# A change to a kernel

A Trainium2 kernel in Tile. Each change is traced through the code before it is run; then its result is given, and at the end why.

## The inputs

From the reference program:

~~~python
D_MODEL = 2048
BATCH = 1
SEQ = 256
DEPTH = 2
N_MIXERS = 2
GLA_HEADS = 4
GLA_DK = D_MODEL // 2
GLA_DV = D_MODEL
GLA_DK_HEAD = GLA_DK // GLA_HEADS
GLA_DV_HEAD = GLA_DV // GLA_HEADS
GLA_RANK = 16
GLA_TAU = 16.0
GLA_CHUNK = 64
FOX_HEADS = 16
FOX_HEAD_DIM = D_MODEL // FOX_HEADS
FOX_Q_BLOCK = 128
D_FF = 5632
CONV_WIDTH = 3
NORM_EPS = 1e-6
MOD_SCALE = 0.1
kernel_name = "hybrid_gla_fox_convffn_adaln"
_drawn_inputs = setup_inputs
def setup_inputs(seed: int = 0) -> dict:
    key = jax.random.key(seed)
    ks = jax.random.split(key, 24)
    n_gla = (DEPTH + 1) // 2
    n_fox = DEPTH // 2
    f32 = jnp.float32
    def w(k, shape, fan_in, scale=1.0):
        return (scale * fan_in ** -0.5) * jax.random.normal(k, shape, f32)
    def gain(k, shape):
        return 1.0 + 0.05 * jax.random.normal(k, shape, f32)
    gla_in = 2 * GLA_DK + 2 * GLA_DV + GLA_RANK
    fox_in = 4 * D_MODEL + FOX_HEADS
    return {
        "x": jax.random.normal(ks[0], (BATCH, SEQ, D_MODEL), f32),
        "c": jax.random.normal(ks[1], (BATCH, D_MODEL), f32),
        "w_mod": w(ks[2], (DEPTH, D_MODEL, 6 * D_MODEL), D_MODEL, MOD_SCALE),
        "b_mod": 0.02 * jax.random.normal(ks[3], (DEPTH, 6 * D_MODEL), f32),
        "norm_mix": gain(ks[4], (DEPTH, D_MODEL)),
        "norm_ffn": gain(ks[5], (DEPTH, D_MODEL)),
        "gla_w_in": w(ks[6], (n_gla, D_MODEL, gla_in), D_MODEL),
        "gla_w_gate": w(ks[7], (n_gla, GLA_RANK, GLA_DK), GLA_RANK),
        "gla_b_gate": 0.1 * jax.random.normal(ks[8], (n_gla, GLA_DK), f32),
        "gla_norm": gain(ks[9], (n_gla, GLA_DV)),
        "gla_w_out": w(ks[10], (n_gla, GLA_DV, D_MODEL), GLA_DV),
        "fox_w_in": w(ks[11], (n_fox, D_MODEL, fox_in), D_MODEL),
        "fox_b_f": 3.0 + 0.5 * jax.random.normal(ks[12], (n_fox, FOX_HEADS), f32),
        "fox_q_norm": gain(ks[13], (n_fox, FOX_HEAD_DIM)),
        "fox_k_norm": gain(ks[14], (n_fox, FOX_HEAD_DIM)),
        "fox_w_out": w(ks[15], (n_fox, D_MODEL, D_MODEL), D_MODEL),
        "ffn_w_up": w(ks[16], (DEPTH, D_MODEL, 2 * D_FF), D_MODEL),
        "ffn_conv_w": w(ks[17], (DEPTH, CONV_WIDTH, 2 * D_FF), CONV_WIDTH),
        "ffn_conv_b": 0.02 * jax.random.normal(ks[18], (DEPTH, 2 * D_FF), f32),
        "ffn_w_down": w(ks[19], (DEPTH, D_FF, D_MODEL), D_FF),
        "norm_final": gain(ks[20], (D_MODEL,)),
    }
def setup_inputs(seed=0):
    import zlib
    import numpy as np
    out = dict(_drawn_inputs(seed))
    spreads = {}
    factors = {'fox_q_norm': 8.0, 'fox_k_norm': 8.0, 'ffn_conv_b': 3.043}
    for name, (base, spread) in spreads.items():
        noise = np.random.default_rng([zlib.crc32(name.encode()), seed]).standard_normal(out[name].shape)
        drawn = base * np.exp(spread * noise) if base else spread * noise
        out[name] = __import__('jax').numpy.asarray(drawn.astype(out[name].dtype))
    for name, factor in factors.items():
        out[name] = (out[name] * factor).astype(out[name].dtype)
    return out
~~~

## The kernel

This version passes the check below. Parts that the changes do not touch are left out, as marked.

~~~python
from collections import deque
from contextlib import ExitStack
import concourse.bass as bass
import concourse.tile as tile
from concourse import mybir
from concourse.masks import make_identity
from concourse._compat import with_exitstack
F32 = mybir.dt.float32
F32R = mybir.dt.float32r
BF16 = mybir.dt.bfloat16
I32 = mybir.dt.int32
AF = mybir.ActivationFunctionType
# ... lines 13 to 15 left out
P = 128
D = 2048
T = 256
TT = T // P
KT = D // P
# ... lines 21 to 23 left out
RANK = 16
CH = 64
GH = 4
FH = 16
SECT = {"sh_m": 0, "sc_m": 1, "g_m": 2, "sh_f": 3, "sc_f": 4, "g_f": 5}
RING = 8
LOOK = 6
AHEAD = 3
WIDE = 4
SLOAD = 100
STAGE = 3
# ... lines 35 to 38 left out
HEAD = 4
# ... lines 40 to 50 left out
PS = (6, 2)
GP0 = 0.9
GP1 = 1.2
NTS = 4
DEFER = True
N5 = 5
MARKS = (4, 9, 16)
# ... lines 58 to 70 stand in the diff
def kernel_body(
    ctx: ExitStack,
    tc: tile.TileContext,
    x, c, w_mod, b_mod, norm_mix, norm_ffn,
    gla_w_in, gla_w_gate, gla_b_gate, gla_norm, gla_w_out,
    fox_w_in, fox_b_f, fox_q_norm, fox_k_norm, fox_w_out,
    ffn_w_up, ffn_conv_w, ffn_conv_b, ffn_w_down, norm_final,
    out,
):
    nc = tc.nc
    const = ctx.enter_context(tc.tile_pool(name="const", bufs=1))
    ring = ctx.enter_context(tc.tile_pool(name="ring", bufs=RING))
    big = ctx.enter_context(tc.tile_pool(name="big", bufs=NBIG))
    accp = ctx.enter_context(tc.tile_pool(name="accp", bufs=2))
    split = ctx.enter_context(tc.tile_pool(name="split", bufs=AHEAD + 1))
    tmp = ctx.enter_context(tc.tile_pool(name="tmp", bufs=2))
    psA = ctx.enter_context(tc.tile_pool(name="psA", bufs=PS[0], space=PSUM))
    psM = ctx.enter_context(tc.tile_pool(name="psM", bufs=PS[1], space=PSUM)) if PS[1] else psA
    cnt = [0]
    order = {"v": None, "f": None, "w": None}
    def nm(s):
        cnt[0] += 1
        return f"{s}_{cnt[0]}"
    def bigt(shape, s="big"):
        return big.tile(shape, F32, tag="s8", name=nm(s))
    def ringt(shape, s="w"):
        return ring.tile(shape, F32, tag="w", name=nm(s))
    def t2(s="t2"):
        return tmp.tile([P, 512], F32, tag="t2", bufs=T2, name=nm(s))
    def t23(s="t2"):
# ... lines 101 to 111 stand in the diff
                order["f"] = None
            order["c"] = nc.scalar.copy(out=hi, in_=src).ins
        with ExitStack() as es:
            if after is not None:
                es.enter_context(tc.issue_after(after))
            order["v"] = nc.vector.tensor_tensor(out=lo, in0=src, in1=hi.bitcast(F32), op=ALU.subtract).ins
        return hi, lo
    def misc():
        return psM.tile([P, 512], F32, tag="m" if PS[1] else "a", name=nm("pm"))
# ... lines 121 to 130 left out
    fill = const.tile([P, 512], BF16, name="fill")
    nc.vector.memset(fill, 1.0)
    epsc = const.tile([P, 1], F32, name="epsc")
# ... lines 134 to 149 left out
    for key, src, cnt_r in (
        ("nmix", norm_mix.rearrange("l (r p) -> (l r) p", p=P), 2 * KT),
        ("nffn", norm_ffn.rearrange("l (r p) -> (l r) p", p=P), 2 * KT),
        ("nfin", norm_final.rearrange("(r p) -> r p", p=P), KT),
        ("gnorm", gla_norm.rearrange("l (r p) -> (l r) p", p=P), KT),
        ("qn", fox_q_norm, 1),
# ... lines 156 to 170 left out
    nc.scalar.activation(cth, craw, AF.Tanh, scale=0.5)
# ... lines 172 to 194 left out
    def load_conv():
        cr = ringt([P, 8, P], "crow")
        nc.sync.dma_start(out=cr[:R88, 0:6, :], in_=ffn_conv_w.rearrange("l t (r p) -> r (l t) p", p=P))
        nc.sync.dma_start(out=cr[:R88, 6:8, :], in_=ffn_conv_b.rearrange("l (r p) -> r l p", p=P))
        def turn(j0):
            def f():
                pc = misc()
                for j in range(4):
# ... lines 203 to 209 stand in the diff
    deferred = []
    resting = deque()
    fin = {}
    startup = {"last": None, "left": SLOAD}
    def sync_load(out, in_):
        with ExitStack() as es:
            if startup["left"] > 0 and startup["last"] is not None:
# ... lines 217 to 219 left out
    def mod_tasks(l, key, f0=0, fn=D, wide=False, defer=False, turn=False):
# ... lines 221 to 225 left out
        def chunk(c0, kt, st):
            def load():
                st[kt] = bigt([P, per, width], "wm") if wide else ringt([P, per, width], "wm")
                src = w_mod[l, kt * P:(kt + per) * P, s * D + c0:s * D + c0 + width]
# ... lines 230 to 254 left out
            def finish():
                m0, mn = c0 // P, width // P
                if defer:
                    pt = psA.tile([P, 512], F32, tag="a", name=nm("pt"))
# ... lines 259 to 261 left out
                    red = pt
                elif turn:
                    red = tmp.tile([P, 8], F32, tag="red", name=nm("red"))
                else:
                    pt = misc()
                    nc.tensor.matmul(pt[:, :4 * mn], quad, st["r"][:, :4 * mn], start=True, stop=True)
                for q0 in range(0, mn if turn else 0, 4):
                    pt = misc()
                    for m in range(min(4, mn - q0)):
                        nc.tensor.transpose(pt[:, m * P:(m + 1) * P], st["a"][:, (q0 + m) * P:(q0 + m + 1) * P],
                                            ident)
                    for m in range(min(4, mn - q0)):
                        blk = pt[:, m * P:(m + 1) * P]
# ... lines 275 to 283 stand in the diff
                                                op=ALU.add)
                if key[:2] == "sc":
                    gsrc = r0["nmix" if key == "sc_m" else "nffn"] + l * KT + m0
                    nc.vector.scalar_tensor_tensor(out=dst, in0=dst, scalar=1.0, in1=vec[:, gsrc:gsrc + mn],
                                                   op0=ALU.add, op1=ALU.mult)
                elif key[0] == "g":
                    nc.vector.tensor_scalar_add(dst, dst, 1.0)
            return load, f
        tasks = []
        for c0 in range(f0, f0 + fn, width):
            st = {}
# ... lines 295 to 297 left out
    def queue(*tasks):
        for t_ in tasks:
            bg.extend(t_)
    def modcol(l, key, m):
        return mod[:, l * 6 + SECT[key], m:m + 1]
    side = deque()
    pace = {"bg": 0.0, "acc": 0.0, "side": 0.0, "sacc": 0.0}
# ... lines 305 to 368 left out
    def bcast_cols(cols, sign=1.0):
# ... lines 370 to 376 left out
    xT = const.tile([P, KT, T], F32, name="xT")
    def fetch_x():
        xs = [bigt([P, D], "xtok") for _ in range(TT)]
        for tt in range(TT):
            nc.sync.dma_start(out=xs[tt], in_=x[0, tt * P:(tt + 1) * P, :])
        return xs
    def load_x(xs, between):
# ... lines 384 to 391 left out
        half_sum()
        with tc.issue_after(between()):
            token_sum(ss["t"][:, 0, :], True, True)
    ss = {}
    def stat(m, end=False):
        if m == 0:
            ss["t"] = tmp.tile([P, 2, T], F32, tag="ss", bufs=1, name=nm("ss"))
# ... lines 399 to 421 stand in the diff
        if first:
            ss["p"] = misc()
        if not fin:
            order["s"] = nc.tensor.matmul(ss["p"][:, :T], onesD, sq, start=first, stop=last, skip_group_check=True).ins
            return
        for tt in range(TT):
            order["s"] = nc.tensor.matmul(ss["p"][:, tt:tt + 1], sq[:, tt * P:(tt + 1) * P], onesD[:, 0:1],
                                          start=(first and tt == 0), stop=(last and tt == 1),
                                          skip_group_check=True).ins
    def table_root(q, src, scale):
        v = tmp.tile([P, 16], F32, tag="rs_v", name=nm("rv"))[:, :4]
        nc.vector.tensor_scalar(out=v, in0=src, scalar1=scale, scalar2=None, op0=ALU.mult)
        root_step(q, v, tmp.tile([P, 16], F32, tag="rs_t", name=nm("rt"))[:, :4])
    def token_rstd(q, n_):
# ... lines 436 to 444 stand in the diff
            top = nk - 1 if block is None else min(b for b in (*block, nk) if b > k) - 1
            while len(made) <= min(k + ahead, top):
                made.append(make(len(made)))
            return made[k]
# ... lines 449 to 492 stand in the diff
        st = {}
        def make(k):
            if k % 4 == 0:
                st["t"] = big.tile([P, 2, 4, T], F32R, tag="s8", name=nm("op"))
            if k % 2 == 0:
                hi, lo = st["t"][:, 0, k % 4:k % 4 + 2, :], st["t"][:, 1, k % 4:k % 4 + 2, :]
                src = tiles[k // 8][:, k % 8:k % 8 + 2, :]
                nc.scalar.copy(out=hi, in_=src)
                nc.vector.tensor_tensor(out=lo, in0=src, in1=hi.bitcast(F32), op=ALU.subtract)
# ... lines 502 to 508 stand in the diff
    gate = {"n": 0}
    fetched = {"load": 0, "split": 0, "use": 0}
    raws, splits = deque(), deque()
    def next_w(kt, cols, hold=None):
        i = fetched["use"]
        assert plan[i][1] == kt and plan[i][3] == tuple(cols), (plan[i][1:], kt, cols)
        fetched["use"] += 1
        run, look = AHEAD if hold is None else hold, LOOK
        if i < STAGE:
            run, look = min(run, STAGE - i), 1
        elif i < NEAR:
# ... lines 520 to 528 stand in the diff
                o = 0
                for c0, cn in cols_:
                    if nk_ == 1:
                        sync_load(wt[:, o:o + cn], w_[kt_ * P:(kt_ + 1) * P, c0:c0 + cn])
                        o += cn
                    else:
                        sync_load(wt[:, :nk_ * cn].rearrange("p (k r) -> p k r", r=cn),
                                  w_[kt_ * P:(kt_ + nk_) * P, c0:c0 + cn].rearrange("(k p) r -> p k r", p=P))
# ... lines 537 to 542 stand in the diff
                    gate["n"] -= 1
                    es.enter_context(tc.issue_after(gate["early"] if gate["n"] > 0 else gate["late"][0]))
                    after = gate["late"][1]
                splits.append(split_w(*raws.popleft(), after))
            fetched["split"] += 1
    def banks():
        return [psA.tile([P, 2, T], F32, tag="a", name=nm("pa")) for _ in range(4)]
# ... lines 550 to 553 left out
    def stream_a(kts, cols, rhs, done=None, base=None):
        ps = banks()
        held = []
        preload([p.rearrange("p j t -> p (j t)") for p in ps], base)
        def mms(m, k, wh, wl, rh, rl, n_=None):
            first, last = base is None and k == kts[0], k == kts[-1]
            ms = slice(m * P, (m + 1) * P)
            o = ps[m // 2][:, m % 2, :]
            for i, (w_, r_) in enumerate(((wh, rh), (wh, rl), (wl, rh))):
                if n_ is None or n_ == i:
# ... lines 564 to 578 stand in the diff
            wh, wl = next_w(k, cols, kts[-1] - k + 1 if tail else None)
            if tail:
                held.append((k, wh, wl, rh, rl))
                continue
# ... lines 583 to 590 stand in the diff
                    for args in held:
                        for m in range(4):
                            mms(m, *args)
                while k == kts[1] and held:
                    args = held.pop(0)
# ... lines 596 to 603 stand in the diff
            tick()
        if done is not None:
            split_to(min(fetched["use"] + 1, len(plan)))
            if len(deferred) > 1:
# ... lines 608 to 635 stand in the diff
                held.clear()
            tick()
        return ps
    def narrow(kts, c0, nn, lhs):
        pa = misc()
        lhs(kts[0])
        nh, nl = next_w(kts[0], [(c0, nn)])
        for k in kts:
            lh, ll = lhs(k)
            cs = slice((k - kts[0]) * nn, (k - kts[0]) * nn + P)
            first, last = k == kts[0], k == kts[-1]
            nc.tensor.matmul(pa[:, :T], nh[:, cs], lh, start=first, stop=False)
            nc.tensor.matmul(pa[:, :T], nh[:, cs], ll, start=False, stop=False)
# ... lines 649 to 667 stand in the diff
    ALL = list(range(KT))
    def log_sigmoid(dst, z, e, bias=None):
        nc.scalar.activation(e, z, AF.Abs)
        nc.scalar.activation(e, e, AF.Exp, scale=-1.0)
        nc.scalar.activation(e, e, AF.Ln, bias=1.0)
        nc.vector.scalar_tensor_tensor(out=dst, in0=z, scalar=0.0, in1=e, op0=ALU.min, op1=ALU.subtract)
    def gla(l, h):
        parts = {}
        pieces = [("a", 6144), ("q", 0), ("k", 1024), ("v0", 2048), ("v1", 3072), ("r0", 4096), ("r1", 5120)]
        def piece(key, kts, c0):
            if key == "a":
                return narrow(kts, c0, RANK, h)
            base = parts.get(key)
# ... lines 681 to 683 left out
        def fold(key, ps):
            if key == "a":
                if key not in parts:
                    parts[key] = tmp.tile([RANK + 1, 3 * P], F32, tag="k1", bufs=1, name="aT")
# ... lines 688 to 702 left out
        for n_ in range(len(BLOCKS) - 1):
            run(ORDERS[n_], ALL[STARTS[n_]:STARTS[n_ + 1]])
        kts = ALL[STARTS[-2]:]
        return kts, pieces, piece, fold, parts
    def gla_rest(l, kts, pieces, piece, fold, parts):
# ... lines 708 to 717 left out
            def f():
                pz = misc()
                nc.tensor.matmul(pz, aT[:, tt * P:(tt + 1) * P], wg[:, hf * 512:(hf + 1) * 512],
                                 start=True, stop=True)
                nc.scalar.copy(out=la[:, tt, hf * 512:(hf + 1) * 512], in_=pz)
# ... lines 723 to 730 left out
            def f():
                pb = misc()
                pb3 = pb.rearrange("p (j t) -> p j t", j=2)
                for j in range(2):
                    for tt in range(TT):
                        nc.tensor.matmul(pb3[:, j, tt * P:(tt + 1) * P], la[:, tt, (f0 + j) * P:(f0 + j + 1) * P],
                                         mgla, start=True, stop=True)
                nc.scalar.activation(eb[:, f0:f0 + 2, :], pb3, AF.Exp)
                nc.scalar.activation(enb[:, f0:f0 + 2, :], pb3, AF.Exp, scale=-1.0)
                bs = t23("bs")
                nc.scalar.copy(out=bs, in_=pb3)
                for j in range(2):
                    b3 = bs[:, j, :192].rearrange("p (n c) -> p n c", c=CH)
                    e3 = ee[:, f0 + j, :].rearrange("p (n c) -> p n c", c=CH)
                    nc.vector.tensor_tensor(out=e3, in0=b3[:, :, CH - 1:CH].to_broadcast([P, 3, CH]), in1=b3,
                                            op=ALU.subtract)
                nc.scalar.activation(ee[:, f0:f0 + 2, :], ee[:, f0:f0 + 2, :], AF.Exp)
            return f
        for tt in range(TT):
# ... lines 750 to 752 left out
        for f0 in range(0, 8, 2):
# ... lines 754 to 762 left out
            def f():
                fs = slice(f0, f0 + 4)
                nc.vector.scalar_tensor_tensor(out=qd[:, fs, :], in0=qd[:, fs, :], scalar=1.0 / 16.0,
                                               in1=eb[:, fs, :], op0=ALU.mult, op1=ALU.mult)
                dec1 = eb[:, fs, 127:128].to_broadcast([P, 4, CH])
                dec2 = eb[:, fs, 191:192].to_broadcast([P, 4, CH])
                nc.vector.tensor_tensor(out=q23[:, fs, 0:64], in0=qd[:, fs, 128:192], in1=dec1, op=ALU.mult)
                nc.vector.tensor_tensor(out=q23[:, fs, 64:128], in0=qd[:, fs, 192:256], in1=dec2, op=ALU.mult)
                nc.vector.tensor_tensor(out=q23[:, fs, 128:192], in0=q23[:, fs, 64:128], in1=dec1, op=ALU.mult)
# ... lines 772 to 777 left out
            def f():
                fs = slice(f0, f0 + 4)
                nc.vector.tensor_tensor(out=kend[:, fs, :], in0=kinv[:, fs, :192], in1=ee[:, fs, :], op=ALU.mult)
                nc.vector.tensor_tensor(out=kinv[:, fs, :], in0=kinv[:, fs, :], in1=enb[:, fs, :], op=ALU.mult)
# ... lines 782 to 847 left out
            def f():
                pb = bcast_cols([grs[:, 2 * hd:2 * hd + 1], grs[:, 2 * hd + 1:2 * hd + 2]])
                m = hd * 4
                o = oT[m // 8][:, m % 8:m % 8 + 4, :]
                nc.vector.tensor_tensor(out=o, in0=o, in1=pb[:, :T].rearrange("p (o t) -> p o t", o=1)
                                        .to_broadcast([P, 4, T]), op=ALU.mult)
# ... lines 854 to 861 left out
        def open_gate(g, b):
            def f():
                r_ = parts["r%d" % g][:, b, :]
                th = t2("th")
                nc.scalar.activation(th, r_, AF.Silu)
                o = oT[g][:, 2 * b:2 * b + 2, :].rearrange("p j t -> p (j t)")
                nc.vector.tensor_tensor(out=o, in0=o, in1=th, op=ALU.mult)
# ... lines 869 to 873 left out
        side.extend(open_gate(0, b) for b in range(4))
        side.extend((normalise(2), normalise(3)))
        side.append(lambda: rhs(0))
        fold("r1", piece("r1", kts, off["r1"]))
        drain_side()
        side.extend(open_gate(1, b) for b in range(4))
        pace["side"], pace["sacc"] = 1.0, 0.0
# ... lines 881 to 891 stand in the diff
        def cums():
            pl = misc()
            for tt in range(TT):
                nc.tensor.transpose(pl[:, tt * FH:(tt + 1) * FH], lf[:, tt * P:(tt + 1) * P], ident[:FH, :FH])
            nc.vector.memset(ltok, 0.0)
            for c0 in (0, 32):
# ... lines 898 to 903 left out
            pn = misc()
            nc.tensor.matmul(pn[:H2, 0:P], ltok[:, 0, :], tri, start=True, stop=True)
            nc.tensor.matmul(pn[:H2, P:T], ltok[:, 0, :], ones, start=True, stop=False)
            nc.tensor.matmul(pn[:H2, P:T], ltok[:, 1, :], tri, start=False, stop=True)
            for cs, src in ((slice(0, P), pn[:H2, 0:P]), (slice(P, 3 * P), pn[:H2, 0:T])):
                nc.scalar.activation(nhl[:, cs], src, AF.Copy, scale=-1.0)
# ... lines 910 to 920 stand in the diff
                    nc.scalar.copy(out=dst, in_=ps[tt * 2 + hf])
        qT = [bigt([P, 8, T], "qT") for _ in range(2)]
        kT = [bigt([P, 8, T], "kT") for _ in range(2)]
        oT = [bigt([P, 8, T], "oTf") for _ in range(2)]
        def qk_group(c0, gain, dst):
            ps = stream_b(ALL, c0, h)
# ... lines 927 to 934 left out
            for b in range(4):
                sq = t2("sqq")
# ... lines 937 to 942 left out
                def f():
                    pt = misc().rearrange("p (j t) -> p j t", j=2)
                    for j in range(2):
                        hh = hp * 2 + j
                        for tt in range(TT):
                            blk = (tt * 2 + hh // 4) * 4 + hh % 4
                            nc.vector.tensor_scalar(out=tok4[:, blk, :], in0=tok4[:, blk, :],
                                                    scalar1=rs[:, blk:blk + 1], scalar2=None, op0=ALU.mult)
                            nc.tensor.transpose(pt[:, j, tt * P:(tt + 1) * P], tok4[:, blk, :], ident)
                    nc.scalar.activation(dst[:, hp * 2:hp * 2 + 2, :], pt, AF.Identity, scale=gain)
# ... lines 953 to 987 left out
        def turn(hd):
            def f():
                s = pts.pop(hd)
                p_ = misc()
                for b in range(3):
                    nc.tensor.transpose(p_[:, b * P:(b + 1) * P], s[:, b * P:(b + 1) * P], ident)
                pts[hd] = t2("pt")[:, :3 * P]
                nc.scalar.copy(out=pts[hd], in_=p_[:, :3 * P])
            return f
        def apply(hd):
            def f():
                pt = pts.pop(hd)
                po = misc()
                nc.tensor.matmul(po[:, 0:T], vt[0][:, hd * P:(hd + 1) * P], pt[:, 0:T], start=True, stop=False)
                nc.tensor.matmul(po[:, P:T], vt[1][:, hd * P:(hd + 1) * P], pt[:, T:3 * P], start=False, stop=True)
                nc.scalar.activation(oT[hd // 8][:, hd % 8, :], po[:, :T], AF.Copy, scale=0.5)
# ... lines 1004 to 1020 left out
            def f():
                o = oT[g][:, 2 * b:2 * b + 2, :]
                nc.vector.scalar_tensor_tensor(out=o, in0=th, scalar=1.0, in1=o, op0=ALU.add, op1=ALU.mult)
# ... lines 1024 to 1041 left out
    def ffn(l, h, first_blocks):
# ... lines 1043 to 1052 left out
            def f():
                y = conv(u, m)
                nc.scalar.activation(u, y, AF.Silu)
            return f
        def val(u, m, sg):
            def f():
                y = conv(u, FT + m)
                nc.vector.tensor_tensor(out=act[m // 8][:, m % 8, :], in0=sg, in1=y, op=ALU.mult)
            return f
        def drain_psum(ps, u=None):
# ... lines 1063 to 1072 left out
        if n_first:
# ... lines 1074 to 1077 left out
            for c0 in groups[:n_first]:
                us[c0] = drain_psum(stream_a(kts, [(c0, 1024)], h))
            rest = ALL[len(kts):]
        for gi, c0 in enumerate(groups):
            if gi < n_first:
                drain_psum(stream_a(rest, [(c0, 1024)], h, base=us[c0].rearrange("p (b j) t -> p b (j t)", j=2)),
                           us[c0])
            else:
                if n_first and gi == n_first:
                    after()
                us[c0] = drain_psum(stream_a(ALL, [(c0, 1024)], h))
# ... lines 1089 to 1095 left out
        u = drain_psum(stream_a(ALL, [(5 * 1024, 512), (DFF + 5 * 1024, 512)], h))
# ... lines 1097 to 1106 left out
    def transpose_out(m, n_):
        for tt in range(TT):
            pt = misc()
            for j in range(n_):
                nc.tensor.transpose(pt[:, j * P:(j + 1) * P], xT[:, m + j, tt * P:(tt + 1) * P], ident)
            cs = slice(m * P, (m + n_) * P)
            nc.vector.tensor_tensor(out=fin["o"][tt][:, cs], in0=pt[:, :n_ * P], in1=fin["g"][:, cs], op=ALU.mult)
    def plan_ffn(l):
# ... lines 1115 to 1119 left out
        for c0 in groups[:n_first]:
            plan_stream(w, ALL[:8], [(c0, 1024)])
        for gi, c0 in enumerate(groups):
            plan_stream(w, ALL[8:] if gi < n_first else ALL, [(c0, 1024)])
        plan_stream(w, ALL, [(5 * 1024, 512), (DFF + 5 * 1024, 512)])
        for g in range(2):
            plan_stream(ffn_w_down[l], range(FT), [(g * 1024, 1024)])
# ... lines 1127 to 1133 stand in the diff
            plan.append((gla_w_in[0], kts[0], len(kts), ((6144, RANK),), False))
        else:
            plan_stream(gla_w_in[0], kts, [(gla_cols[key], 1024)], key[0] == "v")
    for n_, k0 in enumerate(STARTS[:-1]):
        for key in ORDERS[n_]:
            plan_piece(key, ALL[k0:STARTS[n_ + 1]])
# ... lines 1140 to 1147 stand in the diff
    plan_ffn(1)
    early = {}
    def early_load(key, f0, j):
        early[key, f0, j] = wt = bigt([P, 4, HEAD * P], "wm")
        c0 = SECT[key] * D + f0 * P
        src = w_mod[0, 4 * j * P:(4 * j + 4) * P, c0:c0 + HEAD * P]
        sync_load(wt, src.rearrange("(k p) m -> p k m", p=P))
    def early_sum(key, f0, j):
        wt = early.pop((key, f0, j))
        if j == 0:
            early[key, f0] = psA.tile([P, 512], F32, tag="a", name=nm("pe"))
        for g in range(4):
            mm = nc.tensor.matmul(early[key, f0][32 * g:32 * g + 32, :], cz[:, 4 * j + g, :], wt[:, g, :],
                                  start=(j == 0), stop=(j == 3), skip_group_check=True)
        return mm.ins
    def early_finish(key, f0):
        rows_ = t2("er")
        order["f"] = nc.scalar.copy(out=rows_, in_=early.pop((key, f0))).ins
        pt = misc()
# ... lines 1167 to 1169 left out
        dst = mod[:, SECT[key], f0:f0 + HEAD]
        b0 = SECT[key] * KT + f0
# ... lines 1172 to 1176 left out
    todo = [(key, 0, j) for key in ("sc_m", "sh_m") for j in range(4)]
    xs = fetch_x()
    for args in todo[:WIDE]:
# ... lines 1180 to 1189 left out
    for i, args in enumerate(todo):
# ... lines 1191 to 1204 left out
    def staged_h(m):
# ... lines 1206 to 1216 left out
            pace["bg"], pace["acc"] = len(bg + pending) / float(6 * BLOCKS[1] - EASE[1]), 0.0
        if m in need:
            while steps_done[0] < need[m]:
                bg_step()
            flush_resting(True)
        return first_h(m)
    h = lazy(staged_h, KT, 2, MARKS)
    args = gla(0, h)
    queue(mod_tasks(0, "g_m", turn=True))
    queue(mod_tasks(0, "sc_f", 0, 1024, turn=True))
    queue(mod_tasks(0, "sh_f", 0, 1024, defer=True))
    pace["bg"] = BG0
    gla_rest(0, *args)
    drain_bg()
    load_conv()
    nc.sync.dma_start(out=bfc, in_=fox_b_f.rearrange("o r -> r o"))
# ... lines 1233 to 1238 stand in the diff
        queue_halves(1, "m")
        pace["bg"] = SLOW
    ffn(0, lazy(make_h(0, "f"), KT, 2, (8,)), (ALL[:8], between, lambda: set_pace(N2)))
    drain_bg()
# ... lines 1243 to 1252 stand in the diff
    token_rstd(rs, 2)
    last = [psA.tile([P, 512], F32, tag="a", name=nm("po")) for _ in range(TT)]
    for m in range(KT - 4, KT):
        for tt in range(TT):
            with tc.issue_after(order["s"]):
                nc.tensor.transpose(last[tt][:, (m % 4) * P:(m % 4 + 1) * P], xT[:, m, tt * P:(tt + 1) * P], ident)
    for m in range(0, KT, 4):
        cs = slice(m * P, (m + 4) * P)
        for tt in range(TT):
            dst = fin["o"][tt][:, cs]
# ... lines 1263 to 1281 left out
    arrays, args = {}, []
# ... lines 1283 to 1286 left out
    for i, (shape, dtype) in enumerate(_OUTS):
# ... lines 1288 to 1293 left out
~~~

## The check

Each version is built for the chip and then run in the instruction-level simulator with its race detector on. The run must end, and the outputs must be finite and agree with the reference within bounds. A version can fail by a data race, a semaphore race, a deadlock, NaN or inf, wrong values, a read of memory that it has not written, or a refusal by the build. The simulator fills memory that was never written with NaN and refuses most reads of bytes that still belong to an earlier tile. Tile gives a tile its slot at its first write; tiles of one tag take their slots in the order in which the code first writes them, while other ready work may be reordered; a deadlock over slots is found when the kernel is built.

## Change 1, to the kernel above

~~~diff
--- before.py
+++ after.py
@@ -58,13 +58,15 @@
 EASE = (4, 5)
 EARLY = 3
 BG0, BG1 = 0.95, 1.0
-N1, N2, N3, N4 = 26, 151, 152, 156
+N1, N2, N3, N4 = 26, 151, 150, 154
 WAIT = 6
 FP = (1.0, 1.2)
 CONV_PACE = 0.7
 ORDERED = ("v",)
 NBIG = 12
-FILL = (8, 16)
+FILL = (0, 7)
+FIRST_ORDER = (0, 2, 1)
+GATE_AT = 5
 HELD = (16, 48)
 WCOLS = 1024 + 64
 @with_exitstack
@@ -101,11 +103,18 @@
         return t2(s).rearrange("p (j t) -> p j t", j=2)
     def t1(s="t1"):
         return tmp.tile([P, T], F32, tag="t1", bufs=T1, name=nm(s))
-    def split_w(src, moving, after=None):
-        n_ = src.shape[-1]
+    def split_pair(n_, moving):
         o1, o2 = (0, 0) if moving else HELD
         hi = split.tile([P, WCOLS], F32R, tag="wh", name=nm("wh"))[:, o1:o1 + n_]
         lo = split.tile([P, WCOLS], F32R, tag="wl", name=nm("wl"))[:, o2:o2 + n_]
+        return hi, lo
+    def split_w(src, moving, after=None):
+        n_ = src.shape[-1]
+        if n_ < 512 and not moving and n_ > 256:
+            st = big.tile([P, 2, 512], F32R, tag="s8", name=nm("nw"))
+            hi, lo = st[:, 0, :n_], st[:, 1, :n_]
+        else:
+            hi, lo = split_pair(n_, moving)
         with ExitStack() as es:
             if order["f"] is not None:
                 es.enter_context(tc.issue_after(order["f"]))
@@ -203,7 +212,7 @@
                     nc.tensor.transpose(pc[:, j * R88:(j + 1) * R88], cr[:R88, j0 + j, :], ident[:R88, :R88])
                 nc.vector.tensor_copy(out=cw[:, j0:j0 + 4, :], in_=pc[:, :4 * R88].rearrange("p (j r) -> p j r", j=4))
             return f
-        side.extend((turn(0), turn(4)))
+        side.extend([lambda: None] * 9 + [turn(0), lambda: None, turn(4)])
     bfc = const.tile([FH, 1], F32, name="bfc")
     mod = const.tile([P, 12, KT], F32, name="mod")
     bg = deque()
@@ -275,9 +284,14 @@
                         nc.scalar.activation(blk, blk, AF.Copy, accum_out=red[:, q0 + m:q0 + m + 1])
                 dst = mod[:, l * 6 + s, m0:m0 + mn]
                 b0 = l * 96 + s * KT + m0
+                if defer:
+                    return lambda: into(dst, red, m0, mn, b0)
+                into(dst, red if turn else pt, m0, mn, b0)
+            def into(dst, red, m0, mn, b0):
                 if defer or turn:
                     nc.vector.tensor_tensor(out=dst, in0=red[:, :mn], in1=bm[:, b0:b0 + mn], op=ALU.add)
                 else:
+                    pt = red
                     for r in range(4):
                         rs_ = slice(32 * r, 32 * r + 32)
                         nc.vector.tensor_tensor(out=dst[rs_, :], in0=pt[rs_, r:4 * mn:4], in1=bm[rs_, b0:b0 + mn],
@@ -399,23 +413,26 @@
             nc.scalar.activation(ss["t"], xT[:, 0:2, :], AF.Square)
             return
         sq = t23("sq")
-        if end and m == KT - 2:
-            for j in range(2):
-                order["a"] = nc.scalar.activation(sq[:, j, :], xT[:, m + j, :], AF.Square).ins
-                token_sum(sq[:, j, :], False, j == 1)
-            return
         order["a"] = nc.scalar.activation(sq, xT[:, m:m + 2, :], AF.Square).ins
         if end and m == KT - NTS - 2:
             warm = tmp.tile([P, 1], F32, tag="warm", bufs=1, name=nm("warm"))
             nc.scalar.activation(warm, sq[:, 0, 0:1], AF.Abs_reciprocal_sqrt, bias=epsc)
-        if end and m >= KT - NTS:
-            if m == KT - NTS:
-                half_sum()
-                token_sum(ss["t"][:, 0, :], True, False)
-            for j in range(2):
-                token_sum(sq[:, j, :], False, False)
+        if end and m == KT - NTS:
+            half_sum()
+            nc.vector.tensor_tensor(out=sq[:, 0, :], in0=sq[:, 0, :], in1=sq[:, 1, :], op=ALU.add)
+            ss["todo"] = [ss["t"][:, 0, :], sq[:, 0, :]]
         else:
             nc.vector.tensor_tensor(out=ss["t"], in0=ss["t"], in1=sq, op=ALU.add)
+    def last_stat(m):
+        if m % 2 == 0:
+            ss["q"] = t23("sq")
+        sq = ss["q"][:, m % 2, :]
+        order["a"] = nc.scalar.activation(sq, xT[:, m, :], AF.Square).ins
+        ss["todo"].append(sq)
+        if m == KT - 1:
+            with tc.issue_after(order["m"]):
+                for i, sq in enumerate(ss["todo"]):
+                    token_sum(sq, i == 0, i == len(ss["todo"]) - 1)
     def half_sum():
         nc.vector.tensor_tensor(out=ss["t"][:, 0, :], in0=ss["t"][:, 0, :], in1=ss["t"][:, 1, :], op=ALU.add)
     def token_sum(sq, first, last):
@@ -436,9 +453,11 @@
         root_step(q, ss["p"][:, :n_], t1("ra")[:, :n_])
     def root_step(q, src, t):
         order["r"] = nc.scalar.activation(q, src, AF.Abs_reciprocal_sqrt, bias=epsc).ins
+        refine(q, src, t)
+    def refine(q, src, t):
         nc.vector.scalar_tensor_tensor(out=t, in0=src, scalar=EPS, in1=q, op0=ALU.add, op1=ALU.mult)
         nc.vector.scalar_tensor_tensor(out=t, in0=t, scalar=-0.5, in1=q, op0=ALU.mult, op1=ALU.mult)
-        nc.vector.scalar_tensor_tensor(out=q, in0=t, scalar=1.5, in1=q, op0=ALU.add, op1=ALU.mult)
+        return nc.vector.scalar_tensor_tensor(out=q, in0=t, scalar=1.5, in1=q, op0=ALU.add, op1=ALU.mult).ins
     def lazy(make, nk, ahead, block=None):
         made = []
         def get(k, ahead=ahead):
@@ -449,44 +468,94 @@
         return get
     def make_h(l, kind):
         rb = tmp.tile([P, T + 48], F32, tag="rb", bufs=1, name=nm("rb"))[:, :T]
-        token_rstd(rb, T)
-        with tc.issue_after(order["s"]):
-            n_fill = (FILL[0] if deferred else FILL[1]) if (l, kind) != (0, "m") else 0
-            while deferred:
-                deferred.pop(0)()
-            if n_fill:
-                pw = misc()
-                for _ in range(n_fill):
-                    nc.tensor.matmul(pw, fill[:, :P], fill, start=True, stop=True)
         st = {}
+        lead = (l, kind) != (0, "m")
         starts = {(0, "m"): STARTS, (0, "f"): (0, 8)}.get((l, kind), (0,))
+        def cols(m):
+            return modcol(l, "sc_" + kind, m), modcol(l, "sh_" + kind, m)
+        def first_part(m, on_act):
+            t = t1("hn")
+            sc, sh = cols(m)
+            ins = nc.vector.tensor_tensor(out=t, in0=xT[:, m, :], in1=rb, op=ALU.mult).ins
+            hi = st["t"][:, 0, m, :]
+            if on_act:
+                return nc.scalar.activation(hi, t, AF.Identity, scale=sc, bias=sh).ins, ins
+            with tc.issue_after(ins):
+                return nc.vector.tensor_scalar(out=hi, in0=t, scalar1=sc, scalar2=sh, op0=ALU.mult, op1=ALU.add).ins
+        def begin():
+            st["t"] = big.tile([P, 2, 4, T], F32R, tag="s8", name=nm("h"))
+            src, (hi, lo), half = second_split()
+            with tc.issue_after(order["a"]):
+                cast = half(0)[0]
+            order["u"] = order["v"]
+            src_p = ss["p"][:, :T]
+            with tc.issue_after(cast):
+                root = nc.scalar.activation(rb, src_p, AF.Abs_reciprocal_sqrt, bias=epsc).ins
+            with tc.issue_after(order["u"]):
+                edge = first_part(0, False)
+            with tc.issue_after(root):
+                cast = nc.scalar.copy(out=hi[:, 512:], in_=src[:, 512:]).ins
+            with tc.issue_after(edge):
+                with tc.issue_after(cast):
+                    st["hot"], edge = first_part(1, True)
+            with tc.issue_after(edge):
+                refine(rb, src_p, t1("ra"))
+            st["late"] = (src, hi, lo)
+            with tc.issue_after(order["s"]):
+                n_fill = FILL[0] if deferred else FILL[1]
+                st["into"] = [deferred.pop(0)() for _ in range(len(deferred))]
+                if n_fill:
+                    pw = misc()
+                    for _ in range(n_fill):
+                        nc.tensor.matmul(pw, fill[:, :P], fill, start=True, stop=True)
+            fresh["h"] = 4
+        if lead:
+            begin()
+        else:
+            token_rstd(rb, T)
         def make(m):
-            if m % 4 == 0:
+            if m % 4 == 0 and (m or not lead):
                 st["t"] = big.tile([P, 2, 4, T], F32R, tag="s8", name=nm("h"))
             t = t1("hn")
-            sc, sh = modcol(l, "sc_" + kind, m), modcol(l, "sh_" + kind, m)
+            sc, sh = cols(m)
             hi, lo = st["t"][:, 0, m % 4, :], st["t"][:, 1, m % 4, :]
             nc.vector.tensor_tensor(out=t, in0=xT[:, m, :], in1=rb, op=ALU.mult)
+            if lead and m < 2:
+                nc.vector.tensor_scalar(out=t, in0=t, scalar1=sc, scalar2=sh, op0=ALU.mult, op1=ALU.add)
+                ins = nc.vector.tensor_tensor(out=lo, in0=t, in1=hi.bitcast(F32), op=ALU.subtract).ins
+                if m == 0:
+                    w_, wh_, wl_ = st.pop("late")
+                    with tc.issue_after(ins):
+                        nc.vector.tensor_tensor(out=wl_[:, 512:], in0=w_[:, 512:], in1=wh_[:, 512:].bitcast(F32),
+                                                op=ALU.subtract)
+                else:
+                    with tc.issue_after(ins):
+                        for f in st.pop("into"):
+                            f()
+                    st["low"] = ins
+                return hi, lo
             hot = nc.scalar.activation(hi, t, AF.Identity, scale=sc, bias=sh).ins
             with ExitStack() as es:
                 if m == 1 and order["w"] is not None:
                     es.enter_context(tc.issue_after(order["w"]))
                     order["w"] = None
-                if m - max(b for b in starts if b <= m) < 4:
+                if m - max(b for b in starts if b <= m) < 4 and not (lead and m < 8):
                     nc.vector.tensor_scalar(out=t, in0=t, scalar1=sc, scalar2=sh, op0=ALU.mult, op1=ALU.add)
                 else:
                     nc.scalar.activation(t, t, AF.Identity, scale=sc, bias=sh)
             ins = nc.vector.tensor_tensor(out=lo, in0=t, in1=hi.bitcast(F32), op=ALU.subtract).ins
-            if m == 0 and (l, kind) == (0, "m"):
+            if m == 0:
                 with tc.issue_after(ins):
                     split_to(1, 2)
                     with tc.issue_after(hot):
                         split_to(2, 2)
                 order["w"] = order["v"]
             if m in starts:
-                fresh["h"] = True
+                fresh["h"] = 1
             if m == 1:
                 gate["n"], gate["early"], gate["late"] = AHEAD, order["r"], (hot, ins)
+            elif lead and m == 2:
+                gate["n"], gate["early"], gate["late"] = 2, st["hot"], (hot, st["low"])
             return hi, lo
         return make
     def raw_operand(tiles, nk):
@@ -502,7 +571,7 @@
             return st["t"][:, 0, k % 4, :], st["t"][:, 1, k % 4, :]
         return lazy(make, nk, 2)
     plan = []
-    fresh = {"h": False}
+    fresh = {"h": 0}
     def plan_stream(w, kts, cols, moving=False):
         for kt in kts:
             plan.append((w, kt, 1, tuple(cols), moving))
@@ -520,9 +589,22 @@
             look = 2
         split_to(min(i + 1 + run, len(plan)), look)
         return splits.popleft()
-    def split_to(end, look=LOOK):
-        while fetched["split"] < end:
-            while fetched["load"] < min(fetched["split"] + look, len(plan)):
+    def second_split():
+        load_to(fetched["split"] + LOOK)
+        assert fetched["split"] == fetched["use"] + 1
+        fetched["split"] += 1
+        src, mov = raws.popleft()
+        hi, lo = split_pair(src.shape[-1], mov)
+        splits.append((hi, lo))
+        def half(i):
+            cs = slice(512 * i, 512 * i + 512)
+            a = nc.scalar.copy(out=hi[:, cs], in_=src[:, cs]).ins
+            order["v"] = nc.vector.tensor_tensor(out=lo[:, cs], in0=src[:, cs], in1=hi[:, cs].bitcast(F32),
+                                                 op=ALU.subtract).ins
+            return a, order["v"]
+        return src, (hi, lo), half
+    def load_to(end):
+            while fetched["load"] < min(end, len(plan)):
                 w_, kt_, nk_, cols_, mov_ = plan[fetched["load"]]
                 fetched["load"] += 1
                 wt = ringt([P, 1024])
@@ -537,6 +619,9 @@
                         nc.vector.memset(wt[:, nk_ * cn:nk_ * cn + P - cn], 0.0)
                         o = nk_ * cn + P - cn
                 raws.append((wt[:, :o], mov_))
+    def split_to(end, look=LOOK):
+        while fetched["split"] < end:
+            load_to(fetched["split"] + look)
             with ExitStack() as es:
                 after = None
                 if gate["n"] > 0:
@@ -564,15 +649,15 @@
                     mm = nc.tensor.matmul(o, w_[:, ms], r_, start=(first and i == 0 and m % 2 == 0),
                                           stop=last and i == 2, skip_group_check=True)
             return mm.ins
-        def by_part(ms, args):
+        def by_part(ms, *parts):
             edge = None
-            for n_ in range(3):
+            for args, n_ in parts:
                 with ExitStack() as es:
                     if edge is not None:
                         es.enter_context(tc.issue_after(edge))
                     for m in ms:
-                        last_ = mms(m, *args, n_)
-                    edge = last_
+                        edge_ = mms(m, *args, n_)
+                    edge = edge_
         for k in kts:
             rh, rl = rhs(k)
             tail = done is not None and k in kts[-TAIL:]
@@ -583,8 +668,8 @@
             if base is not None and k in kts[:2]:
                 held.append((k, wh, wl, rh, rl))
                 if k == kts[1] and fresh["h"]:
-                    fresh["h"] = False
-                    by_part(range(4), held[0])
+                    fresh["h"] = 0
+                    by_part(range(4), *((held[0], i) for i in range(3)))
                     for m in range(4):
                         mms(m, *held[1])
                 elif k == kts[1]:
@@ -596,8 +681,14 @@
                     for m in range(4, 8):
                         mms(m, *args)
             elif fresh["h"]:
-                fresh["h"] = False
-                by_part(range(8), (k, wh, wl, rh, rl))
+                args = (k, wh, wl, rh, rl)
+                fresh["h"] -= 1
+                if fresh["h"] == 3:
+                    held.append(args)
+                elif fresh["h"] == 2:
+                    by_part(range(8), *lead_parts(held.pop(), args))
+                else:
+                    by_part(range(8), *((args, i) for i in (FIRST_ORDER if kts[0] == 0 and k else (0, 1, 2))))
             else:
                 for m in range(8):
                     mms(m, k, wh, wl, rh, rl)
@@ -608,28 +699,50 @@
                 deferred.pop(0)()
             for m in range(8):
                 for args in held:
-                    mms(m, *args)
-                if m % 2 == 1:
-                    done(m // 2, ps)
+                    order["m"] = mms(m, *args)
+                done(m, ps)
         return ps
-    def stream_b(kts, c0, lhs, base=None):
+    def lead_parts(a, b):
+        return (a, 0), (a, 2), (b, 0), (a, 1), (b, 2), (b, 1)
+    def stream_b(kts, c0, lhs, base=None, extra=None):
         ps = [b.rearrange("p j t -> p (j t)") for b in banks()]
         preload(ps, base)
         held = []
-        def mms(tt, k, wh, wl, lh, ll):
+        def mms(tt, k, wh, wl, lh, ll, n_=None):
             first, last = base is None and k == kts[0], k == kts[-1]
             ts_ = slice(tt * P, (tt + 1) * P)
             for hf in range(2):
                 hs_ = slice(hf * 512, (hf + 1) * 512)
                 o = ps[tt * 2 + hf]
-                nc.tensor.matmul(o, lh[:, ts_], wh[:, hs_], start=first, stop=False, skip_group_check=True)
-                nc.tensor.matmul(o, ll[:, ts_], wh[:, hs_], start=False, stop=False, skip_group_check=True)
-                nc.tensor.matmul(o, lh[:, ts_], wl[:, hs_], start=False, stop=last, skip_group_check=True)
+                for i, (l_, w_) in enumerate(((lh, wh), (ll, wh), (lh, wl))):
+                    if n_ is None or n_ == i:
+                        mm = nc.tensor.matmul(o, l_[:, ts_], w_[:, hs_], start=first and i == 0, stop=last and i == 2,
+                                              skip_group_check=True)
+            return mm.ins
+        def by_part(*parts):
+            edge = None
+            for args, n_ in parts:
+                with ExitStack() as es:
+                    if edge is not None:
+                        es.enter_context(tc.issue_after(edge))
+                    for tt in range(TT):
+                        edge_ = mms(tt, *args, n_)
+                    edge = edge_
         for k in kts:
             lh, ll = lhs(k)
             wh, wl = next_w(k, [(c0, 1024)])
             held.append((k, wh, wl, lh, ll))
-            if base is None or k != kts[0]:
+            if extra is not None:
+                extra(k)
+            if base is None and fresh["h"]:
+                fresh["h"] -= 1
+                if fresh["h"] == 2:
+                    by_part(*lead_parts(*held))
+                    held.clear()
+                elif fresh["h"] < 2:
+                    by_part(*((held[0], i) for i in FIRST_ORDER))
+                    held.clear()
+            elif base is None or k != kts[0]:
                 for tt in range(TT):
                     for args in held:
                         mms(tt, *args)
@@ -649,19 +762,21 @@
             nc.tensor.matmul(pa[:, :T], nl[:, cs], lh, start=False, stop=last)
         return pa
     def residual(l, key, m0):
-        def done(pair, ps):
-            for j in range(2):
-                m = m0 + 2 * pair + j
-                nc.vector.scalar_tensor_tensor(out=xT[:, m, :], in0=ps[pair][:, j, :], scalar=modcol(l, key, m),
-                                               in1=xT[:, m, :], op0=ALU.mult, op1=ALU.add)
-            stat(m0 + 2 * pair, m0 > 0)
-            if fin and m0 and 0 < pair < 3:
+        def done(i, ps):
+            pair, j, m = i // 2, i % 2, m0 + i
+            nc.vector.scalar_tensor_tensor(out=xT[:, m, :], in0=ps[pair][:, j, :], scalar=modcol(l, key, m),
+                                           in1=xT[:, m, :], op0=ALU.mult, op1=ALU.add)
+            if m >= KT - 2:
+                last_stat(m)
+            elif j == 1:
+                stat(m0 + 2 * pair, m0 > 0)
+            if fin and m0 and 0 < pair < 3 and j == 1:
                 transpose_out(m0 + 2 * pair - 2, 2)
         return done
     def add_residual(l, key, kts, rhs):
         ps = stream_a(kts, [(0, 1024)], rhs)
-        for pair in range(4):
-            residual(l, key, 0)(pair, ps)
+        for m in range(8):
+            residual(l, key, 0)(m, ps)
         if l == 1 and key == "g_f":
             prepare_out()
         stream_a(kts, [(1024, 1024)], rhs, residual(l, key, 8))
@@ -881,11 +996,8 @@
         set_pace(N1)
         add_residual(l, "g_m", ALL, rhs)
     def fox(l, h):
-        pf = narrow(ALL, 4 * D, FH, h)
         lf = t1("lf")[:FH, :]
         lfe = t1("lfe")[:FH, :]
-        nc.vector.tensor_scalar(out=lf, in0=pf[:FH, :T], scalar1=bfc, scalar2=None, op0=ALU.add)
-        log_sigmoid(lf, lf, lfe)
         cumt = tmp.tile([P, 2, FH], F32, tag="cumt", bufs=1, name="cumt")
         nhl = tmp.tile([H2, 3 * P], F32R, tag="k1", bufs=1, name="nhl")
         ltok = tmp.tile([P, 2, H2], F32, tag="ltok", bufs=1, name="ltok")
@@ -910,11 +1022,26 @@
                 lo = nhl[32:H2, cs]
                 nc.vector.scalar_tensor_tensor(out=lo, in0=src[32:H2], scalar=-1.0, in1=lo.bitcast(F32),
                                                op0=ALU.mult, op1=ALU.subtract)
-        side.append(cums)
         pace["side"], pace["sacc"] = 1.0, 0.0
         vt = [bigt([P, D], "v") for _ in range(TT)]
+        gates = {}
+        def gate_part(k):
+            if k < GATE_AT:
+                return
+            if k == GATE_AT:
+                gates["w"], gates["p"] = next_w(0, [(4 * D, FH)]), misc()
+            for kk in range(0 if k == GATE_AT else k, k + 1):
+                gh, gl = h(kk)
+                cs = slice(kk * FH, kk * FH + P)
+                for i, (w_, r_) in enumerate(((gates["w"][0], gh), (gates["w"][0], gl), (gates["w"][1], gh))):
+                    nc.tensor.matmul(gates["p"][:, :T], w_[:, cs], r_, start=(kk == 0 and i == 0),
+                                     stop=(kk == KT - 1 and i == 2), skip_group_check=True)
         for g in range(2):
-            ps = stream_b(ALL, 2 * D + g * 1024, h)
+            ps = stream_b(ALL, 2 * D + g * 1024, h, extra=gate_part if g == 0 else None)
+            if g == 0:
+                nc.vector.tensor_scalar(out=lf, in0=gates["p"][:FH, :T], scalar1=bfc, scalar2=None, op0=ALU.add)
+                log_sigmoid(lf, lf, lfe)
+                side.append(cums)
             for tt in range(TT):
                 for hf in range(2):
                     dst = vt[tt][:, g * 1024 + hf * 512:g * 1024 + (hf + 1) * 512]
@@ -1127,7 +1254,7 @@
     def queue_halves(l, kind):
         for f0 in (0, 1024):
             for key in ("sc_", "sh_"):
-                queue(mod_tasks(l, key + kind, f0, 1024, defer=f0 > 0 and DEFER))
+                queue(mod_tasks(l, key + kind, f0, 1024, defer=f0 > 0 and key == "sh_"))
     gla_cols = {"q": 0, "k": 1024, "v0": 2048, "v1": 3072, "r0": 4096, "r1": 5120}
     def plan_piece(key, kts):
         if key == "a":
@@ -1140,8 +1267,10 @@
     for g in range(2):
         plan_stream(gla_w_out[0], ALL, [(g * 1024, 1024)])
     plan_ffn(0)
+    plan_stream(fox_w_in[0], ALL[:GATE_AT + 1], [(2 * D, 1024)], True)
     plan.append((fox_w_in[0], 0, KT, ((4 * D, FH),), False))
-    for c0 in (2 * D, 2 * D + 1024, 0, D, 1024, D + 1024, 3 * D, 3 * D + 1024):
+    plan_stream(fox_w_in[0], ALL[GATE_AT + 1:], [(2 * D, 1024)], True)
+    for c0 in (2 * D + 1024, 0, D, 1024, D + 1024, 3 * D, 3 * D + 1024):
         plan_stream(fox_w_in[0], ALL, [(c0, 1024)], c0 < 3 * D)
     for g in range(2):
         plan_stream(fox_w_out[0], ALL, [(g * 1024, 1024)])
@@ -1233,6 +1362,7 @@
     queue(mod_tasks(0, "sc_f", 1024, 1024))
     queue(mod_tasks(0, "sh_f", 1024, 1024))
     set_pace(8 * FIRST[0] - N5)
+    pace["acc"] = -2.0
     def between():
         drain_bg()
         queue(mod_tasks(0, "g_f"))
@@ -1243,10 +1373,12 @@
     queue(mod_tasks(1, "g_m"))
     queue_halves(1, "f")
     set_pace(N3)
+    pace["acc"] = -2.0
     fox(1, lazy(make_h(1, "m"), KT, 2))
     drain_bg()
     queue(mod_tasks(1, "g_f"))
     set_pace(N4)
+    pace["acc"] = -2.0
     ffn(1, lazy(make_h(1, "f"), KT, 2), None)
     assert fetched["use"] == len(plan) and not side and not bg and not pending
     rs = tmp.tile([P, 2], F32, tag="tq", name=nm("tq"))
~~~

### Trace

1. Hunks in order.
- Constants: N3, N4 and `FILL` change; `FIRST_ORDER` and `GATE_AT` are new.
- `split_w`: pairs move to `split_pair`; a non-moving width of 257 to 511 uses a `big` tile, tag `s8`.
- `load_conv`: side queue gets empty steps.
- `mod_tasks`: a deferred `finish` now returns a lambda that calls `into`; `into` writes `mod`.
- `stat`/`last_stat`: the squares collect in `ss["todo"]` and the sums come after the last matmul.
- `root_step`: split into root and `refine`.
- `make_h`: new `begin`, which does part of h blocks 0 and 1 early; the `into` calls move to `make(1)`.
- `fresh`: becomes a count.
- `split_to`: its load loop moves to `load_to`; `second_split` is new.
- `stream_a`, `stream_b`: part orders, and an `extra` hook.
- `residual`: done per m.
- `fox`: gate projection runs inside the first v stream; the plan matches.
- `queue_halves`: defers only the second half of `sh_`.
- `pace["acc"]` is set to -2.0 at three places.

2. Narrow split. The fox gate is 16 blocks of 16 columns plus 112 of padding: 256 + 112 = 368, so `n_ < 512 and not moving and n_ > 256` holds. The tile [P, 2, 512] is 4 KiB per partition, inside an 8 KiB `s8` slot. The last gate read is columns 240 to 367, inside `st[:, 0, :368]`. In the fox mixer h has 4 tiles, vt 2, qT 2, kT 2, oT 2, and `NBIG = 12`. The extra tile is last read at k = 15 of the first v stream, before qT, kT and oT are written, so it does not come on top of them. Closed.

3. Plan order for fox. `plan_stream(..., ALL[:GATE_AT + 1], ...)` gives kt 0 to 5, then the narrow entry, then kt 6 to 15. In `stream_b`, k = 5 calls `next_w(5, ...)`, then `extra(5)` calls `next_w(0, [(4 * D, FH)])`; k = 6 follows. The assertion is met. `gate_part` runs kk 0 to 5 at k = 5, then one per k; start falls only at kk 0, i 0 and stop at kk 15, i 2. One bank, one group. Closed.

4. Counts in `fresh`. `begin` sets 4. In `stream_a`: k 0 gives 3 and is held; k 1 gives 2 and pops it; k 2 gives 1; k 3 gives 0. In `make(0)`, `fresh["h"] = 1` is executed when m is in starts, and 0 is always there. Does it wipe the 4? `begin()` runs inside `make_h`, before any `make`, while `make(0)` runs at the first `rhs(0)`. So the value becomes 1 before k 0 is multiplied, k 0 takes the plain path `args, i` with 0 after the decrement, and nothing is left held. In `stream_b`, fresh 1 becomes 0, which is below 2: held[0] is issued and cleared. Both still give every product once. This wastes the intended order but loses no value. The indentation in the diff confirms that `if m in starts` is after the early `return hi, lo` for `lead and m < 2`.

5. That last point corrects step 4: with lead true, `make(0)` returns before `fresh["h"] = 1`. The 4 stands and the held route is taken: parts a0, a2, b0, a1, b2, b1, with start only at k 0, i 0, which comes first. Sums are complete. In stream_b, k 0 gives 3 and stays held, k 1 gives 2 and issues both, k 2 and k 3 issue singly.

6. `second_split`. The stream end calls `split_to(min(fetched["use"] + 1, len(plan)))`, so one split is waiting, provided the tail did not go further; `TAIL` is left out. The entry after it is 1024 wide in both ffn and fox. hi 512: is written in `begin` and lo 512: in `make(0)`; the first matmul on that pair follows `rhs(0)`, and so follows both writes in code order. Closed on the printed lines.

7. The statistics. At m = 12 (KT - NTS), `todo` gets the half sum and the folded square; m = 14 and 15 add two. At m = 15 four `token_sum` calls run, the first with start and the last with stop. `order["m"]` is written by `mms` just above `done`. All xT blocks are covered: m 0 to 11 in `ss["t"]`, 12 and 13 folded, 14 and 15 single. `ss["p"]` is made at the first call, before `begin` reads it.

8. The deferred modulation. Who writes each `mod` column before its first read? The unchanged line `queue(mod_tasks(0, "sh_f", 0, 1024, defer=True))` defers blocks from m 0. Formerly `finish` itself did the add into `dst`, and `make_h` ran `deferred.pop(0)()` before any `make`. Now `finish` ends with `return lambda: into(dst, red, m0, mn, b0)`, so the call writes only PSUM. The one printed caller that keeps the result is `st["into"] = [deferred.pop(0)() ...]`, and those lambdas run in `make(1)`.

9. Follow `make_h(0, "f")`. `lead` is true, so `begin` runs at once. `first_part(0, False)` takes `cols(0)`, which holds `modcol(0, "sh_f", 0)`, and uses it as `scalar2=sh` in the VectorE op that writes hi of block 0. `first_part(1, True)` uses column 1 as `bias=sh`. `make(0)` reads column 0 again. Only afterwards does `make(1)` run the `into` that writes `mod[:, 0 * 6 + 3, 0:...]`. Tile keeps program order for reads before a write, so the late write cannot serve them.

10. Could another line have filled those columns? `mod` is a const tile with no memset printed beside it. The other `sh_f` task covers 1024 on, m 8 to 15. The stream end's `deferred.pop(0)()` discards the returned lambda, so that route would write nothing either. Lines 230 to 254 of `mod_tasks` are left out, but in the old version `finish` returned nothing, so an unchanged caller has no result to call. Chunk width does not matter, since the first chunk starts at column 0 in any case.

11. For `queue_halves`, the deferred part is m 8 to 15 of `sh_`, read first at `make(8)`, after `make(1)`. Layers 1 "m" and 1 "f" are sound there. The fault is confined to the first ffn.

12. Weighing. The read of shift columns 0 and 1 of `sh_f` before their write is certain on every schedule. The bytes are fresh const memory holding the NaN fill, not another tile's, so the read is not refused as stale; the NaN enters hi of h block 0, then all ffn sums and xT. No earlier race or build refusal was found. The forecast is NaN on the way to the output, its cause being a read before the write; G is the near alternative name.

Verdict before the run: it produces NaN or inf (chance of passing: 6 in 100).

### Result

The version read memory that it had not written, or went out of bounds.

~~~text
RuntimeError: Attempt to read data for sbuf tensor mod_133 (id: 27) accessed memory that's uninitialized
~~~

## Trying a fix

Steps 8 to 10 found it: `mod_133` is the tile `mod`, read by `begin` in `make_h(0, "f")` before `into` writes `sh_f`. A repair must write columns 0 and 1 earlier; not deferring does so. The patch also calls the lambda that the stream end's pop would discard (step 10).

~~~diff
--- before.py
+++ after.py
@@ -697,5 +697,5 @@
             split_to(min(fetched["use"] + 1, len(plan)))
             if len(deferred) > 1:
-                deferred.pop(0)()
+                deferred.pop(0)()()
             for m in range(8):
                 for args in held:
@@ -1354,5 +1354,5 @@
     queue(mod_tasks(0, "g_m", turn=True))
     queue(mod_tasks(0, "sc_f", 0, 1024, turn=True))
-    queue(mod_tasks(0, "sh_f", 0, 1024, defer=True))
+    queue(mod_tasks(0, "sh_f", 0, 1024))
     pace["bg"] = BG0
     gla_rest(0, *args)
~~~

The plain form writes `mod` inside `finish`, and `drain_bg()` stands before the first ffn; the second half of `sh_f` already takes that form. With nothing deferred there, `FILL[1]` gives 7 fill matmuls in a `misc()` bank, which adds no reader. The remaining risk is the left-out scheduling of the finish, and a second fault in the new lead order or in `second_split`, which the first ffn never reached. Chance of passing: 77 in 100.

The patched version passed the check.

The run confirms the cause; the patched version was not run on a chip. The edit at `queue(mod_tasks(0, "sh_f", 0, 1024))`, second in the diff, cures the fault: `finish` now stores the columns before `drain_bg()` lets the first ffn start. It gives up deferring the first half of `sh_f`; the second halves of `sh_` in layer 1 stay deferred. The stream end's pop is the other place, but whether two tasks ever wait there rests on left-out lines, and no run tested that edit alone. The try is wrong that the first ffn never reached `second_split`: `begin` calls it first, and `tc.issue_after(order["u"])` puts the subtract of `half(0)` ahead of the read in `first_part(0, False)`.

## Why change 1 failed

The rule is the check's: bytes must be written before they are read. In the old kernel, `deferred.pop(0)()` in `make_h` did the add before any `make`, and nothing read the shift columns sooner. By the code, a chip would be harmed too (not run): blocks 0 and 1 would take whatever shift values SBUF held.

The trace in hindsight. The trace's forecast had the right cause but the wrong outcome: it predicted NaN, and the run was refused for an uninitialised read. Steps 8 and 9 decided the cause, by following the returned lambda to `make(1)` behind the reads in `first_part`.

Step 12 is false in "the NaN enters hi of h block 0": the message shows that the read itself was refused as uninitialised. Its remark that the read is not refused as stale holds, since the refusal was of another kind.

Step 4 is false in "So the value becomes 1 before k 0 is multiplied": `make(0)` with `lead` returns earlier and the count stays 4, as step 5 corrected.

Steps 6 and 10 rested partly on left-out lines (`TAIL`, the `mod_tasks` body). Step 11 passes over the lambda that step 10 found discarded at the stream end. The passing run shows the tasks still deferred to be sound in the simulator for the inputs tested, but with that pop mended; whether step 11 held for change 1 itself rests on left-out lines.

To carry over. When a deferred callback is split into a part that computes and a returned part that stores, list every caller and every column range it covers, and check that the store comes before the earliest read, including reads that the same change moves forward.
